# A change to a kernel

A Trainium2 kernel in raw Bass for eight cores. Each change is traced through the code before it is run; then its result is given, and at the end why.

## The inputs

From the reference program:

~~~python
D_MODEL = 1024
BATCH = 8
SEQ = 4096
DEPTH = 4
DEC_BATCH = 8
DEC_SEQ = 64
PAST_LEN = 2048
CHUNK = 64
D_MIX = D_MODEL
D_CONV = D_MIX // 2
D_POOL = D_MIX - D_CONV
CONV_WIDTH = 31
POOL_WINDOWS = (2, 4, 8, 16)
N_POOL_GROUPS = len(POOL_WINDOWS)
POOL_GROUP = D_POOL // N_POOL_GROUPS
MAX_POOL = max(POOL_WINDOWS)
D_FF = 4 * D_MODEL
PLE_DIM = 256
EPS = 1e-6
kernel_name = "hybrid_conv_pool_stream_step"
def setup_inputs(seed: int = 0) -> dict:
    key = jax.random.key(seed)
    ks = jax.random.split(key, 24)
    f32 = jnp.float32
    nrm = lambda k, s, sc: (jax.random.normal(k, s, f32) * sc).astype(f32)
    return {
        "x_prompt": nrm(ks[0], (BATCH, SEQ, D_MODEL), 1.0),
        "x_sample": nrm(ks[1], (DEC_BATCH, DEC_SEQ, D_MODEL), 1.0),
        "p_prompt": nrm(ks[2], (DEPTH, BATCH, SEQ, PLE_DIM), 1.0),
        "p_sample": nrm(ks[3], (DEPTH, DEC_BATCH, DEC_SEQ, PLE_DIM), 1.0),
        "cache_conv": nrm(ks[4], (DEPTH, DEC_BATCH, CONV_WIDTH - 1, D_CONV), 1.0),
        "cache_pool": nrm(ks[5], (DEPTH, DEC_BATCH, MAX_POOL - 1, D_POOL), 1.0),
        "w_in": nrm(ks[6], (DEPTH, D_MODEL, 2 * D_CONV + D_POOL), D_MODEL ** -0.5),
        "conv_w": nrm(ks[7], (DEPTH, CONV_WIDTH, D_CONV), CONV_WIDTH ** -0.5),
        "conv_b": nrm(ks[8], (DEPTH, D_CONV), 0.02),
        "ln_g": 1.0 + nrm(ks[9], (DEPTH, D_CONV), 0.05),
        "ln_b": nrm(ks[10], (DEPTH, D_CONV), 0.02),
        "pool_w": nrm(ks[11], (DEPTH, N_POOL_GROUPS, POOL_GROUP, POOL_GROUP), POOL_GROUP ** -0.5),
        "pool_scale": 1.0 + nrm(ks[12], (DEPTH, D_POOL), 0.05),
        "w_out": nrm(ks[13], (DEPTH, D_MIX, D_MODEL), D_MIX ** -0.5),
        "g_mix": 1.0 + nrm(ks[14], (DEPTH, D_MODEL), 0.05),
        "g_ffn": 1.0 + nrm(ks[15], (DEPTH, D_MODEL), 0.05),
        "g_ple": 1.0 + nrm(ks[16], (DEPTH, D_MODEL), 0.05),
        "w_ff1": nrm(ks[17], (DEPTH, D_MODEL, D_FF), D_MODEL ** -0.5),
        "w_ff2": nrm(ks[18], (DEPTH, D_FF, D_MODEL), D_FF ** -0.5),
        "w_ple": nrm(ks[19], (DEPTH, PLE_DIM, D_MODEL), PLE_DIM ** -0.5),
        "w_gate": nrm(ks[20], (DEPTH, D_MODEL, D_MODEL), D_MODEL ** -0.5),
        "g_final": 1.0 + nrm(ks[21], (D_MODEL,), 0.05),
    }
~~~

## The kernel

This version passes the check below. Parts that the changes do not touch are left out, as marked.

~~~python
# ... lines 1 to 5 stand in the diff
from concourse.bass_utils import run_bass_kernel_spmd
F32 = mybir.dt.float32
BF16 = mybir.dt.bfloat16
ALU = mybir.AluOpType
AF = mybir.ActivationFunctionType
AX = mybir.AxisListType
NCORES = 8
D = 1024
KD = D // 128
SEQ = 4096
DEC = 64
DEPTH = 4
# ... lines 18 to 21 left out
T = 512
NTILE = SEQ // T
UW = 2048
POOL_W = (2, 4, 8, 16)
P = 8
N = T // P
NS = DEC // P
NG = 32
CH = 16
NK = 5
NX = NK * P
SW = 8 * NX * CH
NV = 3 * KD + 4 * 3
C_GMIX, C_GFFN, C_GPLE, C_LG, C_LB, C_PS = 0, 8, 16, 24, 28, 32
C_GFIN = DEPTH * NV
# ... lines 37 to 58 stand in the diff
        self.names = tuple(names.split())
        self.last = tuple(last)
        self.count = 0
    def at(self, l, name):
        if name in self.last:
            return len(self.names) * DEPTH + self.last.index(name) + 1
        return len(self.names) * l + self.names.index(name) + 1
    def mark(self, inst, l, name):
        self.count += 1
# ... lines 68 to 86 stand in the diff
        return nc.dram_tensor(name, list(shape), F32, kind="ExternalInput").ap()
    def dout(name, shape):
        return nc.dram_tensor(name, list(shape), F32, kind="ExternalOutput").ap()
    def dscratch(name, shape):
        return nc.dram_tensor(name, list(shape), BF16, kind="Internal").ap()
    xp = din("xp", [NTILE, KD, 128, T]); xs = din("xs", [128, KD * DEC])
# ... lines 93 to 95 left out
    wall = din("wall", [DEPTH, NU, 128, UW]); swall = din("swall", [DEPTH, 4, 128, SW])
    pwall = din("pwall", [DEPTH, 128, 512])
    yp = dout("yp", [NTILE, KD, 128, T]); ys = dout("ys", [128, KD * DEC])
    ncp = dout("ncp", [DEPTH, 128, 4 * P * 4]); npp = dout("npp", [DEPTH, 128, 4 * P * 2])
# ... lines 100 to 105 stand in the diff
        def sem(name):
            return st.enter_context(nc.semaphore(name))
        x = [sb("x%d" % s, [128, KD, T], F32) for s in range(2)]
        h = [sb("h%d" % s, [128, KD, T], BF16) for s in range(2)]
        hid = sb("hid", [128, 32, T], BF16)
        ffr = [sb("ffr%d" % i, [128, UW], BF16) for i in range(NF)]
        mxr = [sb("mxr%d" % i, [128, UW], BF16) for i in range(NM)]
        plw = sb("plw", [128, UW], BF16)
        wpl = sb("wpl", [128, 512], BF16)
        smr = [sb("smr%d" % i, [128, SW], BF16) for i in range(2)]
        pt = sb("pt", [128, 2, T], BF16)
        c2 = sb("c2", [128, NG, 4 + N], BF16)
        cv = sb("cv", [128, 4, T], F32)
        cvg = cv.reshape([128, 8, 4, N])
        X = sb("X", [128, 4, T], F32)
# ... lines 121 to 123 left out
        sq0 = [sb("sqm%d" % i, [128, T], BF16) for i in range(4)]
# ... lines 125 to 150 left out
        pS = sb("pS", [128, 2, DEC], BF16)
        hcS = sb("hcS", [128, NG * 4], F32); huS = sb("huS", [128, 4, P, 2], F32); hoS = sb("hoS", [128, 4, P, 2], F32)
        bank = [st.enter_context(nc.psum_tensor("bank%d" % i, [128, 512], F32)) for i in range(8)]
        bkF, bkM, bkT, bkS = bank[0:3], bank[3:6], bank[6], bank[7]
# ... lines 155 to 160 stand in the diff
        pll = [sem("pll%d" % a) for a in range(2)]; wpll = [sem("wpll%d" % a) for a in range(2)]
        xl = [[sem("xl%d%d" % (s, i)) for i in range(2)] for s in range(2)]
        ptl = sem("ptl"); cmv = sem("cmv"); xmv = sem("xmv"); yst = [sem("yst%d" % i) for i in range(2)]
        tlo = sem("tlo"); npo = sem("npo")
        pF, pG, pW, pC, pL, pQ, pO = [sem("p" + n) for n in "FGWCLQO"]
        pT = {k: sem("pT" + k) for k in "mfgy"}
        aQ = {k: sem("aQ" + k) for k in "mfgy"}
        aR = {k: sem("aR" + k) for k in "mfgy"}
        aT, aGl, aU, aHc, aHu, aSc, aSu = [sem("a" + n) for n in ("T", "Gl", "U", "Hc", "Hu", "Sc", "Su")]
        aRl, aLq, aLm, aLr, aSi, aPm, aTl = [sem("a" + n) for n in ("Rl", "Lq", "Lm", "Lr", "Si", "Pm", "Tl")]
        dH = {k: sem("dH" + k) for k in "mfgy"}
        dF, dXG, dXO, dTP, dSq, dC, dTl, dCv = [sem("d" + n) for n in ("F", "XG", "XO", "TP", "Sq", "C", "Tl", "Cv")]
        dL2, dV, dSb, dMu, dPd, dPx = [sem("d" + n) for n in ("L2", "V", "Sb", "Mu", "Pd", "Px")]
        gA = {k: sem("gA" + k) for k in "mfgy"}
        gS1, gW, gMu, gWS = [sem("g" + n) for n in ("S1", "W", "Mu", "WS")]
        sxl, spl, shc, shu, scm, sxm, sst, sso, sys_ = [sem("s_" + n) for n in ("x", "p", "hc", "hu", "cm", "xm", "st", "so", "ys")]
        sPE, sACT, sDVE = sem("sPE"), sem("sACT"), sem("sDVE")
        tp = Steps(sPE, "st_m ln q st_f st_g ple", ("st_y",))
# ... lines 179 to 190 left out
        def ybuf(k):
            return cv[:, k, :] if k < 4 else X[:, k - 4, :]
# ... lines 193 to 198 left out
        def mx_gate(j, q):
            return mx_base(j) + q
        def mx_w(j, q):
            return mx_base(j) + (4 if j >= 1 else 0) + q
        def mx_o(j, q):
            return mx_base(j) + (10 if j >= 1 else 6) + q
        MX = []
        for j in range(-1, NI + 1):
            if j >= 1:
                MX += [(j - 1, U_G + q, pG, 16 * (j - 1) + 4 * (q + 1)) for q in range(4)]
# ... lines 209 to 219 stand in the diff
        FF_AT = load_counts([n // 32 for n in range(32 * NI)], NF)
# ... lines 221 to 259 stand in the diff
                n = 32 * j + f
# ... lines 261 to 274 stand in the diff
            if j + 1 < NI and f in p.c:
                n = 4 * (j + 1) + p.c.index(f)
                if n + 2 < 4 * NI and mine((n + 2) // 4):
                    e.wait_ge(pC, n + 1)
                    load_sm(e, n + 2)
            if 1 <= j < NI and f == p.g[1] + 1 and mine(j):
                e.wait_ge(pG, 16 * j)
                if sample_gate(j) is not None:
                    e.wait_ge(sPE, tp.at(sample_gate(j), "ple"))
                load_plw(e, j)
            if j + 2 < NI and f == p.q and mine(j + 2):
                e.wait_ge(pQ, 4 * (j + 2))
                if sample_mix(j) is not None:
                    e.wait_ge(sPE, tp.at(sample_mix(j), "q"))
                load_wpl(e, j + 2)
# ... lines 290 to 310 left out
        def ffbank_free(e, n):
# ... lines 312 to 316 left out
            else:
                e.wait_ge(dF, 8 * jp + op - 32 + 1)
        def pe(e):
            def stat(kind, n, buf):
                e.wait_ge(gA[kind], 7 * n + 7)
                e.matmul(bkT[:, 0:T], lhsT=ones_d[:, :], rhs=buf[:, 0:T], start=True, stop=True).then_inc(pT[kind], 1)
# ... lines 323 to 477 left out
            def pool_mm(j):
# ... lines 479 to 483 left out
                for g in range(4):
                    bk = mixbank(j, 32 + g)
                    mixbank_free(e, j, 32 + g)
                    e.matmul(bk[:, 0:T], lhsT=wpl[:, g * 128:(g + 1) * 128], rhs=h[s][:, 4 + g, :], start=True, stop=True).then_inc(pQ, 1)
# ... lines 488 to 493 left out
            def w_out(j, m):
# ... lines 495 to 500 left out
                if mm == 0:
                    e.wait_ge(mxl[MX_AT[n][0]][n % NM], 16 * MX_AT[n][1])
# ... lines 503 to 518 left out
            for j in range(-1, NI + 1):
                p = plan_of(j)
                mix = j + 1 < NI
                for f in range(32):
# ... lines 523 to 527 left out
                    if j >= 1:
                        if f == p.sg:
                            e.wait_ge(aR["f"], 2 * min(j + 1, NI))
                            stat("g", j - 1, sq1[1])
                            if sample_gate(j) is not None:
                                stat_s(sample_gate(j), "g")
                        if f in p.g:
                            for m in range(4):
                                gate(j, 4 * p.g.index(f) + m)
# ... lines 537 to 549 stand in the diff
                        if f in p.w:
                            for q in range(4):
                                w_in(j, 4 * p.w.index(f) + q)
# ... lines 553 to 565 left out
        def act(e):
            def square(kind, n, k, src):
                acc, sq = (acc1, sq1) if kind == "g" else (acc0, sq0)
                nb = len(sq)
                if k > nb:
                    e.wait_ge(gA[kind], 7 * n + k - nb)
                e.activation(out=acc[:, :] if k == 0 else sq[k % nb][:, :], in_=src, func=AF.Square).then_inc(aQ[kind], 1)
            def root(kind, n):
                r = r0
                e.wait_ge(pT[kind], n + 1)
                e.activation(out=r[:, :], in_=bkT[:, 0:T], func=AF.Ln, bias=epsb[:, 0:1]).then_inc(aR[kind], 1)
                e.wait_ge(aR[kind], 2 * n + 1)
                e.activation(out=r[:, :], in_=r[:, :], func=AF.Exp, scale=-0.5).then_inc(aR[kind], 1)
            def square_s(l, kind):
                ta.mark(e.activation(out=sqS[:, :, :], in_=xS[:, :, :], func=AF.Square), l, "sq_" + kind)
            def root_s(l, kind):
                e.wait_ge(sPE, tp.at(l, "st_" + kind))
# ... lines 583 to 593 left out
            def gate(j, m):
                i = j - 1
                e.wait_ge(pG, 16 * i + 2 * m + 1)
                if m >= 3:
                    e.wait_ge(dXG, 8 * i + m - 2)
# ... lines 599 to 608 stand in the diff
                e.wait_ge(pW, 12 * i + 2 * m + 1)
# ... lines 610 to 612 left out
            def halos(j):
                i = j + 1
                l, ti = layer_of(i), tile_of(i)
                if i >= 1:
# ... lines 617 to 623 stand in the diff
                e.activation(out=ub[:, :, :, 0:2], in_=hist_u[:, l, :, :, :], func=AF.Copy).then_inc(aHu, 1)
            def u_evict(j, m):
                i = j + 1
                e.wait_ge(pW, 12 * i + 9 + m)
                e.activation(out=ub[:, m, :, 2:2 + N], in_=phases(mixbank(j, 24 + m)[:, 0:T], N), func=AF.Copy).then_inc(aU, 1)
            def u_save(j):
                i = j + 1
                e.wait_ge(aU, 4 * i + 4)
                e.activation(out=hist_u[:, layer_of(i), :, :, :], in_=ub[:, :, :, N:N + 2], func=AF.Copy).then_inc(aSu, 1)
            def c_save(j):
                i = j + 1
                e.wait_ge(cmv, 128 * (i + 1))
                e.activation(out=hist_c[:, layer_of(i), :, :], in_=c2[:, :, N:N + 4], func=AF.Copy).then_inc(aSc, 1)
# ... lines 637 to 640 left out
            def ln_square(j, m):
                i = j + 1
                e.wait_ge(dCv, 4 * i + m + 1)
                e.activation(out=phases((tg[1], tg[2], acc0, r0)[m][:, :], N), in_=conv_out(m), func=AF.Square).then_inc(aLq, 1)
            def ln_root(j):
                i = j + 1
                e.wait_ge(pL, i + 1)
                e.activation(out=mn[:, :], in_=bkT[:, 0:N], func=AF.Copy).then_inc(aLm, 1)
                e.activation(out=m2[:, :], in_=bkT[:, 0:N], func=AF.Square).then_inc(aLm, 1)
# ... lines 650 to 653 left out
            def ln_root_s(l):
                e.wait_ge(sPE, tp.at(l, "ln"))
# ... lines 656 to 661 left out
            def silu(j, m):
                i = j + 1
                l = layer_of(i)
# ... lines 665 to 677 stand in the diff
                ta.mark(e.activation(out=tailS[:, :, :], in_=tailS[:, :, :], func=AF.Copy, scale=0.5), l, "tl")
                e.wait_ge(shc, 16 * (l + 1))
                ta.mark(e.activation(out=c2S[:, :, 0:4], in_=phases(hcS[:, :], 4), func=AF.Copy, scale=2.0), l, "hc")
# ... lines 681 to 687 stand in the diff
                if l:
# ... lines 689 to 692 left out
            for j in range(-1, NI + 1):
# ... lines 694 to 704 stand in the diff
                    if 0 <= j < NI and f >= 18 and f % 2 == 0:
                        k = (f - 18) // 2
                        e.wait_ge(dF, 8 * j + k + 1)
                        square("g", j, k, x[j % 2][:, k, :])
                    if j >= 1:
# ... lines 710 to 728 left out
                        if f == p.g[1] + 1:
                            gate_square(j, 7)
                            if sample_gate(j) == DEPTH - 1:
# ... lines 732 to 749 stand in the diff
                                    e.wait_ge(sxl, 16)
# ... lines 751 to 773 left out
                        if f in p.c:
# ... lines 775 to 777 left out
                            if f == p.c[3] and sample_mix(j) is not None:
                                ls = sample_mix(j)
                                e.wait_ge(sDVE, td.at(ls, "cv"))
                                ta.mark(e.activation(out=lqS[:, :, :], in_=cvS[:, :, :], func=AF.Square), ls, "lq")
                        if f == p.ln:
# ... lines 783 to 788 stand in the diff
                        if f == p.si:
# ... lines 790 to 809 left out
        def dve(e):
            def scale_rows(kind, n, s, l, gbase):
                r = r0
                e.wait_ge(aR[kind], 2 * n + 2)
                for k in range(KD):
                    e.scalar_tensor_tensor(out=ybuf(k) if kind == "y" else h[s][:, k, :], in0=ybuf(k) if kind == "y" else x[s][:, k, :],
                                           scalar=tcol(l, gbase, k), in1=r[:, :], op0=ALU.mult, op1=ALU.mult).then_inc(dH[kind], 1)
# ... lines 817 to 833 left out
            def ff_add(j, m):
                s = j % 2
                e.wait_ge(pF, 40 * j + 33 + m)
                e.tensor_tensor(out=x[s][:, m, :], in0=bkF[(40 * j + 32 + m) % 3][:, 0:T], in1=x[s][:, m, :], op=ALU.add).then_inc(dF, 1)
            def gate(j, m):
# ... lines 839 to 842 left out
                e.wait_ge(pG, 16 * i + 2 * m + 2)
# ... lines 844 to 856 stand in the diff
                if last:
                    l = layer_of(i)
                    if l and m == 0:
                        e.wait_ge(tlo, 16 * l)
                    e.scalar_tensor_tensor(out=tail[:, m, :, :], in0=phases(tg[m % 3][:, :], N)[:, :, N - 4:N], scalar=1.0,
                                           in1=phases(bk[:, 0:T], N)[:, :, N - 4:N], op0=ALU.add, op1=ALU.mult).then_inc(dTl, 1)
# ... lines 863 to 871 left out
                                               scalar=1.0, in1=phases(bkS[:, 256:512], NS)[:, :, NS - 4:NS], op0=ALU.add, op1=ALU.mult), l, "tl")
# ... lines 873 to 880 stand in the diff
                                       op0=ALU.mult, op1=ALU.add).then_inc(dCv, 1)
# ... lines 882 to 888 left out
            def pool_diff(j, g):
# ... lines 890 to 893 left out
                if g == 3:
                    e.wait_ge(pW, 12 * i + 12)
# ... lines 896 to 905 left out
            def pool_diff_s(l, g):
                s = pbS if g in (3, 0) else paS
                e.wait_ge(gWS, 19 * l + GW_END[g])
# ... lines 909 to 915 stand in the diff
                e.wait_ge(sDVE, td.at(l, "cv"))
                td.mark(e.tensor_reduce(out=sfS[:, 0:NS], in_=cvS.rearrange("p g n -> p n g"), axis=AX.X, op=ALU.add), l, "s1")
                e.wait_ge(sACT, ta.at(l, "lq"))
                td.mark(e.tensor_reduce(out=sfS[:, NS:2 * NS], in_=lqS.rearrange("p g n -> p n g"), axis=AX.X, op=ALU.add), l, "s2")
                e.wait_ge(sDVE, td.at(l, "s2"))
                td.mark(e.tensor_copy(out=s12S[:, :], in_=sfS[:, :]), l, "sc")
            def ln_apply(j):
# ... lines 923 to 925 left out
                e.tensor_tensor(out=m2[:, :], in0=bkT[:, N:2 * N], in1=m2[:, :], op=ALU.subtract).then_inc(dV, 1)
# ... lines 927 to 932 left out
                for m in (2, 3):
                    e.wait_ge(dSb, 4 * i + m + 1)
                    e.tensor_tensor(out=conv_out(m), in0=conv_out(m), in1=over(rs[:, :], 8, N),
                                    op=ALU.mult).then_inc(dMu, 1)
# ... lines 937 to 955 left out
            for g, w in enumerate(POOL_W):
                for pos in range(w - 1):
                    e.memset(invcnt[:, g, pos % P, pos // P:pos // P + 1], 1.0 / (pos + 1)).then_inc(dset, 1)
# ... lines 959 to 962 left out
            for j in range(-1, NI + 1):
                p = plan_of(j)
                mix = j + 1 < NI
                for f in range(32):
# ... lines 967 to 973 left out
                    if j >= 1:
# ... lines 975 to 981 left out
                        if f == p.g[1] + 1 and sample_gate(j) is not None:
                            l = sample_gate(j)
                            e.wait_ge(sPE, tp.at(l, "ple"))
                            td.mark(e.scalar_tensor_tensor(out=tS[:, :, :], in0=tS[:, :, :], scalar=1.0, in1=phases(bkS[:, 0:512], DEC),
                                                           op0=ALU.add, op1=ALU.mult), l, "tp")
                            e.wait_ge(sDVE, td.at(l, "tp"))
# ... lines 988 to 994 stand in the diff
                        i = j + 1
                        l = layer_of(i)
                        ls = sample_mix(j)
                        if f == p.sm:
# ... lines 999 to 1020 left out
                        if f == p.q and ls is not None:
                            e.wait_ge(sPE, tp.at(ls, "q"))
# ... lines 1023 to 1034 left out
        def pool(e):
# ... lines 1036 to 1088 left out
            def ln_add(j, m):
# ... lines 1090 to 1093 left out
                sum_ = phases(tg[0][:, :], N)
# ... lines 1095 to 1110 stand in the diff
            e.affine_select(out=v, in_=v, compare_op=ALU.is_ge, fill=0.0, base=0, pattern=[[-CH, P], [0, CH]],
                            channel_multiplier=1).then_inc(gset, 1)
            e.wait_ge(gset, 2)
            e.affine_select(out=v, in_=v, compare_op=ALU.is_ge, fill=0.0, base=CH - 1, pattern=[[CH, P], [0, CH]],
# ... lines 1115 to 1124 left out
            e.dma_start(out=pS[:, :, :], in_=psm[0].rearrange("k p t -> p k t")).then_inc(spl, 16)
# ... lines 1126 to 1130 left out
            for j in range(-1, NI + 1):
                p = plan_of(j)
# ... lines 1133 to 1162 stand in the diff
                                if k:
                                    add("m", i, k)
                        if f == p.w[2]:
                            tile_windows(j, 3)
                        if f == p.c[0]:
# ... lines 1168 to 1176 left out
                        if f == p.ln:
                            e.wait_ge(aLr, 2 * i + 2)
                            for m in (0, 1):
                                e.wait_ge(dSb, 4 * i + m + 1)
                                e.tensor_tensor(out=conv_out(m), in0=conv_out(m), in1=over(rs[:, :], 8, N),
                                                op=ALU.mult).then_inc(gMu, 1)
                            if sample_mix(j) is not None:
                                sample_windows(sample_mix(j))
                        if f in p.o:
                            for m in range(4):
                                k = 4 * p.o.index(f) + m
# ... lines 1188 to 1196 stand in the diff
            e.dma_start(out=cbt[:, :], in_=cbd[:, :]).then_inc(setup, 16)
# ... lines 1198 to 1200 left out
            for hh in range(2):
                load_x(1, hh)
            for j in range(-1, NI + 1):
                p = plan_of(j)
# ... lines 1205 to 1222 stand in the diff
                    if mix:
                        l = layer_of(i)
                        ls = sample_mix(j)
                        if f == p.w[1]:
                            e.wait_ge(dC, 4 * i + 4)
                            for b in range(P):
                                e.dma_start(out=c2[CH * b:CH * (b + 1), :, 4:4 + N],
                                            in_=cb[:, 0:4, b * N:(b + 1) * N]).then_inc(cmv, 16)
# ... lines 1231 to 1240 left out
                        if f == p.c[0]:
# ... lines 1242 to 1246 left out
                                    e.dma_start(out=huS.rearrange("p m a n -> p (m a n)"), in_=cpl[ls + 1]).then_inc(shu, 16)
                            if tile_of(i) == NTILE - 1:
# ... lines 1249 to 1266 stand in the diff
            e.wait_ge(sst, 16 * DEPTH)
# ... lines 1268 to 1280 left out
def inputs(x_prompt, x_sample, p_prompt, p_sample, cache_conv, cache_pool, w_in, conv_w, conv_b,
# ... lines 1282 to 1298 left out
    swall = sw.transpose(0, 3, 1, 2, 4, 5, 6).reshape(DEPTH, 4, 128, SW)
# ... lines 1300 to 1312 left out
    wall = np.stack(units, 1)
# ... lines 1314 to 1352 left out
~~~

## The check

Each version is built for the chip and then run in the instruction-level simulator with its race detector on. The run must end, and the outputs must be finite and agree with the reference within bounds. A version can fail by a data race, a semaphore race, a deadlock, NaN or inf, wrong values, a read of memory that it has not written, or a refusal by the build. The simulator fills memory that was never written with NaN and refuses most reads of bytes that still belong to an earlier tile. The race detector takes semaphore waits and drains, with what follows from them, as order. Queue order serves between TensorE's matmuls and transposes, except in the row-tile case below; on another engine it does not order a compute instruction's write after an earlier compute instruction's read, whatever the distance. It also counts as data races, when nothing orders them, two engines on one PSUM bank and 32-partition quadrant, reads included; two matmuls from different row tiles of one tiling mode into one bank and quadrant; and two Pool instructions in which different Q7 cores both read or both write the same 16 partitions, the cores being counted from each operand's start partition. A wait on an engine's compute instruction covers its earlier compute instructions. Most reads of SBUF or PSUM bytes last written under another tensor's name are refused, padding included.

## Change 1, to the kernel above

~~~diff
--- before.py
+++ after.py
@@ -1,5 +1,6 @@
 import collections
 import contextlib
+import itertools
 import numpy as np
 import concourse.bass as bass
 import concourse.mybir as mybir
@@ -37,22 +38,32 @@
 NCOL = C_GFIN + KD
 U_W, U_O, U_F1, U_F2, U_G, U_P, NU = 0, 6, 10, 26, 42, 46, 47
 CV = ((0, 6), (6, 4), (10, 4), (14, 4), (18, 4), (22, 4), (26, 4), (30, 4), (34, 4), (38, 4), (42, 5))
-CV_LAYERS = (1, 2, 3, 0)
 NI = NTILE * DEPTH
+ITEMS = [(t, l) for l in range(DEPTH) for t in range(NTILE)]
+INDEX = {it: i for i, it in enumerate(ITEMS)}
+FIRST = [min(i for i in range(NI) if ITEMS[i][1] == l) for l in range(DEPTH)]
+LEAVES = [i + 2 >= NI or ITEMS[i + 2][0] != ITEMS[i][0] for i in range(NI)]
+OUT_AT = list(itertools.accumulate(int(v) for v in LEAVES))
 NF = 5
 NM = 3
 GORD = (3, 2, 1, 0)
 GW_END = {3: 7, 2: 13, 1: 17, 0: 19}
+NCV = NU + 5
+CV_SLOT = {}
+for l_ in range(1, DEPTH):
+    t0_ = 32 * (FIRST[l_ - 1] + 1 if l_ > 1 else 1)
+    for n_ in range(NCV):
+        CV_SLOT[t0_ + n_ * 32 * 6 // NCV] = (l_, n_)
 class Plan:
     def __init__(self, kind):
         self.kind = kind
-        self.sg, self.g, self.sy, self.xq, self.sm = 1, (4, 5), -1, (), 7
-        self.w, self.c, self.ln, self.q, self.si, self.o, self.sf = (9, 10, 11), (12, 13, 14, 15), 16, 20, 21, (22, 23), 25
-        if kind == "first":
-            self.xq = (3, 4, 5, 6)
-        if kind == "reload":
-            self.sy, self.xq, self.sm = 7, (10, 11, 12, 13), 14
-            self.w, self.c, self.ln, self.q, self.si, self.o, self.sf = (16, 17, 18), (19, 20, 21, 22), 23, 26, 27, (28, 29), 31
+        self.sg, self.g, self.sy, self.xq, self.sm = 0, (3, 4), -1, (), 6
+        self.w, self.c, self.ln, self.q, self.si, self.o, self.sf = (8, 9, 10), (11, 12, 14, 15), 16, 20, 21, (22, 23), 25
+        if kind in ("first", "fresh", "result"):
+            self.xq, self.sm = (6, 7, 7, 8), 9
+            self.w, self.c, self.ln, self.q, self.si, self.o, self.sf = (11, 12, 13), (14, 15, 17, 18), 19, 23, 24, (25, 26), 28
+        if kind == "result":
+            self.sy = 6
 class Steps:
     def __init__(self, sem, names, last=()):
         self.sem = sem
@@ -68,19 +79,25 @@
         assert self.count == self.at(l, name), (name, l, self.count)
         inst.then_inc(self.sem, 1)
 def tile_of(i):
-    return 2 * (i // 8) + i % 2
+    return ITEMS[i][0]
 def layer_of(i):
-    return (i // 2) % DEPTH
+    return ITEMS[i][1]
 def plan_of(j):
     if j < 1:
         return Plan("first")
-    return Plan("reload" if layer_of(j - 1) == DEPTH - 1 else "normal")
+    if layer_of(j - 1) == DEPTH - 1:
+        return Plan("result")
+    return Plan("fresh" if LEAVES[j - 1] else "normal")
+def x_loads(i):
+    return sum(1 for k in range(i % 2, i + 1, 2) if k < 2 or LEAVES[k - 2])
+def results(i):
+    return sum(1 for k in range(i + 1) if ITEMS[k][1] == DEPTH - 1)
 def sample_mix(j):
-    return (j + 1) // 2 if j in (-1, 1, 3, 5) else None
+    return FIRST.index(j + 1) if j + 1 in FIRST else None
 def sample_gate(j):
-    return (j - 1) // 2 if j in (1, 3, 5, 7) else None
+    return FIRST.index(j - 1) if j - 1 in FIRST else None
 def sample_ff(j):
-    return j // 2 if j in (0, 2, 4, 6) else None
+    return FIRST.index(j) if j in FIRST else None
 def build_program():
     nc = bass.Bass("TRN2", target_bir_lowering=False)
     def din(name, shape):
@@ -100,6 +117,7 @@
     ncs = dout("ncs", [DEPTH, 128, 4 * P * 4]); nps = dout("nps", [DEPTH, 128, 4 * P * 2])
     wb = dscratch("wb", [DEPTH, NU, 128, UW]); swb = dscratch("swb", [DEPTH, 4, 128, SW])
     pwb = dscratch("pwb", [DEPTH, 128, 512])
+    xb = nc.dram_tensor("xb", [NTILE, KD, 128, T], F32, kind="Internal").ap()
     with contextlib.ExitStack() as st:
         def sb(name, shape, dt):
             return st.enter_context(nc.sbuf_tensor(name, list(shape), dt))
@@ -155,6 +173,8 @@
         setup = sem("setup"); ready = sem("ready"); dset = sem("dset"); gset = sem("gset")
         cvd = [[sem("cvd%d_%d" % (a, g)) for g in range(len(CV))] for a in range(2)]
         cvs = [sem("cvs%d" % a) for a in range(2)]; cvp = [sem("cvp%d" % a) for a in range(2)]
+        wff = [sem("wff%d" % i) for i in range(NF)]; wmx = [sem("wmx%d" % i) for i in range(NM)]
+        wsm = [sem("wsm%d" % i) for i in range(2)]; wpw = sem("wpw"); wpe = sem("wpe")
         ffl = [[sem("ffl%d%d" % (a, i)) for i in range(NF)] for a in range(2)]
         mxl = [[sem("mxl%d%d" % (a, i)) for i in range(NM)] for a in range(2)]
         sml = [[sem("sml%d%d" % (a, i)) for i in range(2)] for a in range(2)]
@@ -209,11 +229,12 @@
             if j + 1 < NI:
                 MX += [(j + 1, U_W + q, pW, 12 * (j + 1) + 2 * (q + 1)) for q in range(6)]
                 MX += [(j + 1, U_O + q, pO, 8 * (j + 1) + 2 * (q + 1)) for q in range(4)]
+        MX0 = [n for n, u in enumerate(MX) if u[0] == 0]
         def load_counts(items, nbuf):
             seen = collections.Counter()
             out = []
             for n, i in enumerate(items):
-                a = 0 if i < 2 else 1
+                a = 0 if i < 1 else 1
                 seen[(a, n % nbuf)] += 1
                 out.append((a, seen[(a, n % nbuf)]))
             return out
@@ -221,39 +242,84 @@
         MX_AT = load_counts([u[0] for u in MX], NM)
         SM_AT = load_counts([n // 4 for n in range(4 * NI)], 2)
         ONE_AT = load_counts(range(NI), 1)
-        def source(e, i, u):
+        def stored(e, sems, n):
+            e.wait_ge(sems[n % len(sems)], 16 * (n // len(sems) + 1))
+        def copied(e, i, u):
             l = layer_of(i)
-            if i < 2:
-                return wall[l, u]
-            if i in (2, 4, 6, 8):
+            if l and i == FIRST[l]:
                 g = [n for n, (u0, c) in enumerate(CV) if u0 <= u < u0 + c][0]
-                idx = CV_LAYERS.index(l)
-                e.wait_ge(cvd[idx % 2][g], 16 * CV[g][1] * (idx // 2 + 1))
-            return wb[l, u]
+                e.wait_ge(cvd[l % 2][g], 16 * CV[g][1] * ((l + 1) // 2))
         def load_ff(e, n):
             j, f = divmod(n, 32)
-            src = source(e, j, (U_F1 if f < 16 else U_F2 - 16) + f)
+            u = (U_F1 if f < 16 else U_F2 - 16) + f
+            if n - NF in range(32):
+                stored(e, wff, n - NF)
+            if j == 1:
+                stored(e, wff, f)
+            copied(e, j, u)
+            src = wall[0, u] if j == 0 else wb[layer_of(j), u]
             e.dma_start(out=ffr[n % NF][:, :], in_=src).then_inc(ffl[FF_AT[n][0]][n % NF], 16)
         def load_mx(e, n):
-            src = source(e, MX[n][0], MX[n][1])
+            i, u = MX[n][0:2]
+            if n >= NM and MX[n - NM][0] == 0:
+                stored(e, wmx, MX0.index(n - NM))
+            if i == 1:
+                stored(e, wmx, [MX[k][1] for k in MX0].index(u))
+            copied(e, i, u)
+            src = wall[0, u] if i == 0 else wb[layer_of(i), u]
             e.dma_start(out=mxr[n % NM][:, :], in_=src).then_inc(mxl[MX_AT[n][0]][n % NM], 16)
         def load_sm(e, n):
             i, m = divmod(n, 4)
             l = layer_of(i)
-            if i in (2, 4, 6, 8):
-                idx = CV_LAYERS.index(l)
-                e.wait_ge(cvs[idx % 2], 16 * 4 * (idx // 2 + 1))
-            src = swall[l, m] if i < 2 else swb[l, m]
-            e.dma_start(out=smr[n % 2][:, :], in_=src).then_inc(sml[SM_AT[n][0]][n % 2], 16)
+            if n - 2 in range(4):
+                stored(e, wsm, n - 2)
+            if i == 1:
+                stored(e, wsm, m)
+            if l and i == FIRST[l]:
+                e.wait_ge(cvs[l % 2], 16 * 4 * ((l + 1) // 2))
+            e.dma_start(out=smr[n % 2][:, :], in_=swall[0, m] if i == 0 else swb[l, m]).then_inc(sml[SM_AT[n][0]][n % 2], 16)
         def load_wpl(e, i):
             l = layer_of(i)
-            if i in (2, 4, 6, 8):
-                idx = CV_LAYERS.index(l)
-                e.wait_ge(cvp[idx % 2], 16 * (idx // 2 + 1))
-            e.dma_start(out=wpl[:, :], in_=pwall[l] if i < 2 else pwb[l]).then_inc(wpll[ONE_AT[i][0]], 16)
+            if i == 1:
+                e.wait_ge(wpw, 16)
+            if l and i == FIRST[l]:
+                e.wait_ge(cvp[l % 2], 16 * ((l + 1) // 2))
+            e.dma_start(out=wpl[:, :], in_=pwall[0] if i == 0 else pwb[l]).then_inc(wpll[ONE_AT[i][0]], 16)
         def load_plw(e, i):
-            src = source(e, i, U_P)
-            e.dma_start(out=plw[:, :], in_=src).then_inc(pll[ONE_AT[i][0]], 16)
+            if i == 1:
+                e.wait_ge(wpe, 16)
+            copied(e, i, U_P)
+            e.dma_start(out=plw[:, :], in_=wall[0, U_P] if i == 0 else wb[layer_of(i), U_P]).then_inc(pll[ONE_AT[i][0]], 16)
+        def used_units(j, f):
+            p = plan_of(j)
+            used = []
+            if j >= 1 and f in p.g:
+                used += [mx_gate(j, 2 * p.g.index(f) + q) for q in range(2)]
+            if j + 1 < NI and f in p.w:
+                used += [mx_w(j, 2 * p.w.index(f) + q) for q in range(2)]
+            if j + 1 < NI and f in p.o:
+                used += [mx_o(j, 2 * p.o.index(f) + q) for q in range(2)]
+            return used
+        def write_back(e, j, f):
+            p = plan_of(j)
+            if j == 0:
+                u = (U_F1 if f < 16 else U_F2 - 16) + f
+                e.wait_ge(ffl[0][f % NF], 16 * FF_AT[f][1])
+                e.dma_start(out=wb[0, u], in_=ffr[f % NF][:, :]).then_inc(wff[f % NF], 16)
+            for n in used_units(j, f):
+                if MX[n][0] == 0:
+                    e.wait_ge(mxl[0][n % NM], 16 * MX_AT[n][1])
+                    e.dma_start(out=wb[0, MX[n][1]], in_=mxr[n % NM][:, :]).then_inc(wmx[MX0.index(n) % NM], 16)
+            if j == -1 and f in p.c:
+                m = p.c.index(f)
+                e.wait_ge(sml[0][m % 2], 16 * SM_AT[m][1])
+                e.dma_start(out=swb[0, m], in_=smr[m % 2][:, :]).then_inc(wsm[m % 2], 16)
+            if j == -1 and f == p.q:
+                e.wait_ge(wpll[0], 16)
+                e.dma_start(out=pwb[0], in_=wpl[:, :]).then_inc(wpw, 16)
+            if j == 1 and f == p.g[0]:
+                e.wait_ge(pll[0], 16)
+                e.dma_start(out=wb[0, U_P], in_=plw[:, :]).then_inc(wpe, 16)
         def loads(e, j, f, mine):
             p = plan_of(j)
             if 0 <= j < NI:
@@ -261,14 +327,7 @@
                 if n + NF < 32 * NI and mine((n + NF) // 32):
                     e.wait_ge(pF, 40 * j + 2 * f + 2 if f < 16 else 40 * j + 33 + (f - 16) // 2)
                     load_ff(e, n + NF)
-            used = []
-            if j >= 1 and f in p.g:
-                used += [mx_gate(j, 2 * p.g.index(f) + q) for q in range(2)]
-            if j + 1 < NI and f in p.w:
-                used += [mx_w(j, 2 * p.w.index(f) + q) for q in range(2)]
-            if j + 1 < NI and f in p.o:
-                used += [mx_o(j, 2 * p.o.index(f) + q) for q in range(2)]
-            for n in used:
+            for n in used_units(j, f):
                 if n + NM < len(MX) and mine(MX[n + NM][0]):
                     e.wait_ge(MX[n][2], MX[n][3])
                     load_mx(e, n + NM)
@@ -537,13 +596,13 @@
                         if f == p.g[1] + 1 and sample_gate(j) is not None:
                             ple_s(sample_gate(j))
                         if f == p.sy:
-                            stat("y", tile_of(j - 1), sq0[3])
+                            stat("y", results(j - 1) - 1, sq0[3])
                             if sample_gate(j) is not None:
                                 stat_s(DEPTH - 1, "y")
                     if mix:
                         if f == p.sm:
-                            if p.kind == "reload":
-                                e.wait_ge(aR["y"], 2 * tile_of(j - 1) + 2)
+                            if p.kind == "result":
+                                e.wait_ge(aR["y"], 2 * results(j - 1))
                             stat("m", j + 1, sq0[3])
                             if sample_mix(j) is not None:
                                 stat_s(sample_mix(j), "m")
@@ -599,10 +658,12 @@
                 e.activation(out=tg[m % 3][:, :], in_=mixbank(j, 2 * m)[:, 0:T], func=AF.Tanh, scale=0.5).then_inc(aT, 1)
             def gate_square(j, k):
                 i = j - 1
+                if layer_of(i) < DEPTH - 1 and LEAVES[i]:
+                    return
                 e.wait_ge(dXG, 8 * i + k + 1)
                 if layer_of(i) == DEPTH - 1:
-                    square("y", tile_of(i), k, ybuf(k))
-                else:
+                    square("y", results(i) - 1, k, ybuf(k))
+                elif not LEAVES[i]:
                     square("m", j + 1, k, x[i % 2][:, k, :])
             def glu(j, m):
                 i = j + 1
@@ -617,7 +678,7 @@
                     e.wait_ge(pC, 4 * i)
                     e.wait_ge(pQ, 4 * i)
                 if ti >= 1:
-                    pi = i - 1 if i % 2 else i - 7
+                    pi = INDEX[(ti - 1, l)]
                     e.wait_ge(aSc, pi + 1)
                     e.wait_ge(aSu, pi + 1)
                 e.activation(out=c2[:, :, 0:4], in_=hist_c[:, l, :, :], func=AF.Copy).then_inc(aHc, 1)
@@ -665,13 +726,20 @@
                 e.wait_ge(xmv, 128 * (i + 1))
                 e.activation(out=h[i % 2][:, m, :], in_=X[:, m, :], func=AF.Silu, bias=tcol(l, C_LB, m),
                              scale=tcol(l, C_LG, m)).then_inc(aSi, 1)
+            def x_move(j):
+                i = j + 1
+                e.wait_ge(dMu, 2 * i + 2)
+                e.wait_ge(gMu, 2 * i + 2)
+                for a in range(P):
+                    e.dma_start(out=X[:, :, a * N:(a + 1) * N],
+                                in_=cv.reshape([128, 32, N])[CH * a:CH * (a + 1), :, :]).then_inc(xmv, 16)
             def pool_evict(j, g):
                 i = j + 1
                 e.wait_ge(pQ, 4 * i + g + 1)
                 e.activation(out=h[i % 2][:, 4 + g, :], in_=mixbank(j, 32 + g)[:, 0:T], func=AF.Copy,
                              scale=tcol(layer_of(i), C_PS, g)).then_inc(aPm, 1)
             def mix_s(l):
-                i = 2 * l
+                i = FIRST[l]
                 e.wait_ge(pW, 12 * i + 8)
                 ta.mark(e.activation(out=tS[:, 0:4, :], in_=phases(bkS[:, 0:256], DEC), func=AF.Tanh, scale=0.5), l, "tg")
                 e.wait_ge(sDVE, td.at(l, "tl"))
@@ -681,7 +749,7 @@
                 e.wait_ge(shu, 16 * (l + 1))
                 ta.mark(e.activation(out=ubS[:, :, :, 0:2], in_=huS[:, :, :, :], func=AF.Copy), l, "hu")
             def u_evict_s(l):
-                e.wait_ge(pW, 12 * 2 * l + 12)
+                e.wait_ge(pW, 12 * FIRST[l] + 12)
                 ta.mark(e.activation(out=ubS[:, :, :, 2:2 + NS], in_=bkS[:, 0:256].rearrange("p (m a n) -> p m a n", m=4, n=NS),
                                      func=AF.Copy), l, "u")
                 e.wait_ge(sACT, ta.at(l, "u"))
@@ -694,11 +762,12 @@
                 p = plan_of(j)
                 mix = j + 1 < NI
                 for f in range(32):
+                    if j >= 1 and f == 0:
+                        e.wait_ge(dF, 8 * (j - 1) + 8)
+                        square("g", j - 1, 7, x[(j - 1) % 2][:, 7, :])
                     if 0 <= j < NI and f < 16:
                         relu(j, f)
                     if j >= 1 and f == 0:
-                        e.wait_ge(dF, 8 * (j - 1) + 8)
-                        square("g", j - 1, 7, x[(j - 1) % 2][:, 7, :])
                         if sample_gate(j) is not None:
                             e.wait_ge(sDVE, td.at(sample_gate(j), "xf"))
                             square_s(sample_gate(j), "g")
@@ -732,18 +801,18 @@
                                 e.wait_ge(sDVE, td.at(DEPTH - 1, "xg"))
                                 square_s(DEPTH - 1, "y")
                         if f == p.sy:
-                            root("y", tile_of(j - 1))
+                            root("y", results(j - 1) - 1)
                             if sample_gate(j) is not None:
                                 root_s(DEPTH - 1, "y")
                     if mix:
                         i = j + 1
                         if f in p.xq:
                             for k in (2 * p.xq.index(f), 2 * p.xq.index(f) + 1):
-                                e.wait_ge(xl[i % 2][k // 4], 16 * (i // 8 + 1))
+                                e.wait_ge(xl[i % 2][k // 4], 16 * x_loads(i))
                                 square("m", i, k, x[i % 2][:, k, :])
                         if f == p.sm:
-                            if p.kind == "reload":
-                                e.wait_ge(dH["y"], 8 * tile_of(j - 1) + 8)
+                            if p.kind == "result":
+                                e.wait_ge(dH["y"], 8 * results(j - 1))
                             ls = sample_mix(j)
                             if ls is not None:
                                 if ls == 0:
@@ -783,6 +852,8 @@
                             ln_root(j)
                             if sample_mix(j) is not None:
                                 ln_root_s(sample_mix(j))
+                        if f == p.ln + 1:
+                            x_move(j)
                         if f == p.q:
                             for g in range(4):
                                 pool_evict(j, g)
@@ -844,13 +915,13 @@
                 e.scalar_tensor_tensor(out=t[:, :], in0=t[:, :], scalar=1.0, in1=mixbank(j, 2 * m + 1)[:, 0:T],
                                        op0=ALU.add, op1=ALU.mult).then_inc(dTP, 1)
                 e.wait_ge(dTP, 8 * i + m + 1)
-                dst = ybuf(m) if layer_of(i) == DEPTH - 1 else x[s][:, m, :]
+                dst = ybuf(m) if LEAVES[i] else x[s][:, m, :]
                 e.scalar_tensor_tensor(out=dst, in0=t[:, :], scalar=0.5, in1=x[s][:, m, :], op0=ALU.mult, op1=ALU.add).then_inc(dXG, 1)
             def glu(j, m):
                 i = j + 1
                 bk = mixbank(j, 17 + 2 * m)
-                if m == 0 and plan_of(j).kind == "reload":
-                    e.wait_ge(yst[1], 16 * (tile_of(j - 1) + 1))
+                if m == 0 and j >= 1 and LEAVES[j - 1]:
+                    e.wait_ge(yst[1], 16 * OUT_AT[j - 1])
                 e.wait_ge(aGl, 4 * i + m + 1)
                 e.wait_ge(pW, 12 * i + 2 * m + 2)
                 last = tile_of(i) == NTILE - 1
@@ -873,8 +944,8 @@
             def conv_evict(j, m):
                 i = j + 1
                 l = layer_of(i)
-                if m == 0 and plan_of(j).kind == "reload":
-                    e.wait_ge(yst[0], 16 * (tile_of(j - 1) + 1))
+                if m == 0 and j >= 1 and LEAVES[j - 1]:
+                    e.wait_ge(yst[0], 16 * OUT_AT[j - 1])
                 e.wait_ge(pC, 4 * i + m + 1)
                 bias = cbt[:, l * NG:(l + 1) * NG].rearrange("p (g m) -> p g m", m=4)[:, :, m:m + 1].to_broadcast([128, 8, N])
                 e.scalar_tensor_tensor(out=conv_out(m), in0=phases(mixbank(j, 28 + m)[:, 0:T], N), scalar=0.5, in1=bias,
@@ -909,7 +980,7 @@
                 td.mark(e.scalar_tensor_tensor(out=phases(hS[:, 4 + g, :], NS), in0=s[:, :, 2:2 + NS], scalar=1.0 / POOL_W[g],
                                                in1=ubS[:, g, :, 2:2 + NS], op0=ALU.mult, op1=ALU.subtract), l, "d%d" % g)
             def conv_evict_s(l):
-                e.wait_ge(pC, 4 * 2 * l + 4)
+                e.wait_ge(pC, 4 * FIRST[l] + 4)
                 bias = cbt[:, l * NG:(l + 1) * NG].rearrange("p (g o) -> p g o", o=1).to_broadcast([128, NG, NS])
                 td.mark(e.scalar_tensor_tensor(out=cvS[:, :, :], in0=phases(bkS[:, 0:256], NS), scalar=0.5, in1=bias,
                                                op0=ALU.mult, op1=ALU.add), l, "cv")
@@ -988,7 +1059,7 @@
                             td.mark(e.scalar_tensor_tensor(out=xS[:, :, :], in0=tS[:, :, :], scalar=0.5, in1=xS[:, :, :],
                                                            op0=ALU.mult, op1=ALU.add), l, "xg")
                         if f == p.sy:
-                            scale_rows("y", tile_of(j - 1), (j - 1) % 2, None, 0)
+                            scale_rows("y", results(j - 1) - 1, (j - 1) % 2, None, 0)
                             if sample_gate(j) is not None:
                                 scale_rows_s(DEPTH - 1, "y", None, 0)
                     if mix:
@@ -1095,16 +1166,15 @@
                 e.tensor_tensor(out=phases(sq0[1][:, :], N) if m == 3 else sum_, in0=conv_out(0) if m == 1 else sum_,
                                 in1=conv_out(m), op=ALU.add).then_inc(gS1, 1)
             def convert(l, n):
-                idx = CV_LAYERS.index(l)
                 if 6 <= n < 10:
-                    e.dma_start(out=swb[l, n - 6], in_=swall[l, n - 6]).then_inc(cvs[idx % 2], 16)
+                    e.dma_start(out=swb[l, n - 6], in_=swall[l, n - 6]).then_inc(cvs[l % 2], 16)
                     return
                 if n == 10:
-                    e.dma_start(out=pwb[l], in_=pwall[l]).then_inc(cvp[idx % 2], 16)
+                    e.dma_start(out=pwb[l], in_=pwall[l]).then_inc(cvp[l % 2], 16)
                     return
                 u = n if n < 6 else n - 5
                 g = [a for a, (u0, c) in enumerate(CV) if u0 <= u < u0 + c][0]
-                e.dma_start(out=wb[l, u], in_=wall[l, u]).then_inc(cvd[idx % 2][g], 16)
+                e.dma_start(out=wb[l, u], in_=wall[l, u]).then_inc(cvd[l % 2][g], 16)
             e.memset(ones_b[:, :], 1.0 / DC).then_inc(gset, 1)
             v = ones_b.rearrange("p (a c) -> p a c", c=CH)
             e.wait_ge(gset, 1)
@@ -1133,30 +1203,31 @@
                 mix = j + 1 < NI
                 i = j + 1
                 for f in range(32):
-                    loads(e, j, f, lambda n: n < 2)
-                    if 0 <= j < 8 and f < 26:
-                        convert(CV_LAYERS[j // 2], 26 * (j % 2) + f)
+                    loads(e, j, f, lambda n: n < 1)
+                    if 32 * j + f in CV_SLOT:
+                        convert(*CV_SLOT[32 * j + f])
                     if j >= 1 and f == 0:
                         add("g", j - 1, 7)
                     if 0 <= j < NI and f >= 20 and f % 2 == 0:
                         add("g", j, (f - 18) // 2)
                     if j >= 1:
-                        kind, n = ("y", tile_of(j - 1)) if layer_of(j - 1) == DEPTH - 1 else ("m", j + 1)
-                        if f == p.g[0]:
+                        kind, n = ("y", results(j - 1) - 1) if layer_of(j - 1) == DEPTH - 1 else ("m", j + 1)
+                        inner = layer_of(j - 1) == DEPTH - 1 or not LEAVES[j - 1]
+                        if inner and f == p.g[0]:
                             add(kind, n, 1)
                             add(kind, n, 2)
-                        if f == p.g[1]:
+                        if inner and f == p.g[1]:
                             for k in range(3, 7):
                                 add(kind, n, k)
-                        if f == p.g[1] + 1:
+                        if inner and f == p.g[1] + 1:
                             add(kind, n, 7)
                         if f == 8 and j < NI:
                             e.wait_ge(pG, 16 * j)
                             e.dma_start(out=pt[:, :, :], in_=pp[layer_of(j), tile_of(j)].rearrange("k p t -> p k t")).then_inc(ptl, 16)
-                            l = (j + 1) // 2
-                            if sample_gate(j) is not None and l < DEPTH:
-                                e.wait_ge(sPE, tp.at(l - 1, "ple"))
-                                e.dma_start(out=pS[:, :, :], in_=psm[l].rearrange("k p t -> p k t")).then_inc(spl, 16)
+                            l = sample_gate(j)
+                            if l is not None and l + 1 < DEPTH:
+                                e.wait_ge(sPE, tp.at(l, "ple"))
+                                e.dma_start(out=pS[:, :, :], in_=psm[l + 1].rearrange("k p t -> p k t")).then_inc(spl, 16)
                     if mix:
                         if f in p.xq:
                             for k in (2 * p.xq.index(f), 2 * p.xq.index(f) + 1):
@@ -1188,9 +1259,17 @@
                                 if k:
                                     add("f", i, k)
         def sp(e):
-            def load_x(ti, hh):
-                e.dma_start(out=x[ti % 2][:, 4 * hh:4 * hh + 4, :],
-                            in_=xp[ti][4 * hh:4 * hh + 4].rearrange("k p t -> p k t")).then_inc(xl[ti % 2][hh], 16)
+            def load_x(i, hh):
+                ti, l = ITEMS[i]
+                if l:
+                    e.wait_ge(yst[hh], 16 * OUT_AT[INDEX[(ti, l - 1)]])
+                src = xb if l else xp
+                e.dma_start(out=x[i % 2][:, 4 * hh:4 * hh + 4, :],
+                            in_=src[ti][4 * hh:4 * hh + 4].rearrange("k p t -> p k t")).then_inc(xl[i % 2][hh], 16)
+            def store_x(i, hh):
+                dst = yp if layer_of(i) == DEPTH - 1 else xb
+                e.dma_start(out=dst[tile_of(i)][4 * hh:4 * hh + 4].rearrange("k p t -> p k t"),
+                            in_=(cv, X)[hh][:, :, :]).then_inc(yst[hh], 16)
             for hh in range(2):
                 load_x(0, hh)
             e.dma_start(out=tab[:, :], in_=tabd[:, :]).then_inc(setup, 16)
@@ -1205,18 +1284,20 @@
                 mix = j + 1 < NI
                 i = j + 1
                 for f in range(32):
-                    loads(e, j, f, lambda n: n >= 2)
+                    write_back(e, j, f)
+                    loads(e, j, f, lambda n: n >= 1)
+                    if j >= 1 and LEAVES[j - 1] and f in p.g:
+                        hh = p.g.index(f)
+                        e.wait_ge(dXG, 8 * (j - 1) + 4 * hh + 4)
+                        if mix:
+                            load_x(j + 1, hh)
+                        if layer_of(j - 1) < DEPTH - 1:
+                            store_x(j - 1, hh)
                     if j >= 1 and layer_of(j - 1) == DEPTH - 1:
-                        ti = tile_of(j - 1)
-                        if mix and f in p.g:
-                            hh = p.g.index(f)
-                            e.wait_ge(dXG, 8 * (j - 1) + 4 * hh + 4)
-                            load_x(ti + 2, hh)
                         if f == p.sy + 1:
                             for hh in range(2):
-                                e.wait_ge(dH["y"], 8 * ti + 4 * hh + 4)
-                                e.dma_start(out=yp[ti][4 * hh:4 * hh + 4].rearrange("k p t -> p k t"),
-                                            in_=(cv, X)[hh][:, :, :]).then_inc(yst[hh], 16)
+                                e.wait_ge(dH["y"], 8 * (results(j - 1) - 1) + 4 * hh + 4)
+                                store_x(j - 1, hh)
                             if sample_gate(j) is not None:
                                 e.wait_ge(sDVE, td.at(DEPTH - 1, "y"))
                                 e.dma_start(out=ys[:, :], in_=xS.rearrange("p k n -> p (k n)")).then_inc(sys_, 16)
@@ -1249,18 +1330,13 @@
                                 e.wait_ge(aSu, i + 1)
                                 e.dma_start(out=npp[l], in_=hist_u[:, l, :, :, :].rearrange("p m a n -> p (m a n)")).then_inc(npo, 16)
                         if f == p.ln + 1:
-                            e.wait_ge(dMu, 2 * i + 2)
-                            e.wait_ge(gMu, 2 * i + 2)
-                            for a in range(P):
-                                e.dma_start(out=X[:, :, a * N:(a + 1) * N],
-                                            in_=cv.reshape([128, 32, N])[CH * a:CH * (a + 1), :, :]).then_inc(xmv, 16)
                             if ls is not None:
                                 e.wait_ge(sDVE, td.at(ls, "mu"))
                                 for a in range(P):
                                     e.dma_start(out=XS[:, :, a * NS:(a + 1) * NS],
                                                 in_=cvS[CH * a:CH * (a + 1), :, :]).then_inc(sxm, 16)
             for hh in range(2):
-                e.wait_ge(yst[hh], 16 * NTILE)
+                e.wait_ge(yst[hh], 16 * OUT_AT[-1])
             e.wait_ge(sys_, 16)
             e.wait_ge(tlo, 16 * DEPTH)
             e.wait_ge(npo, 16 * DEPTH)
~~~

### Trace

1. The diff, hunk by hunk.
- Header: adds `import itertools`. Replaces `CV_LAYERS` by `ITEMS`, `INDEX`, `FIRST`, `LEAVES`, `OUT_AT`, `CV_SLOT`; rewrites the slots in `Plan`.
- Helpers: `tile_of`, `layer_of`, `plan_of`, `x_loads`, `results`, and the `sample_*` functions.
- Adds the DRAM scratch `xb`, and the semaphores `wff`, `wmx`, `wsm`, `wpw`, `wpe`.
- Loads: `load_counts` splits at item 0/1. Loads of items from 1 on read bf16 scratch; `write_back` stores item 0's weights into that scratch from SBUF.
- PE: index of the "y" statistics and the wait on `aR["y"]`.
- ACT: `gate_square` filter, `halos` index, `x_move` moved from SP, square 7 moved ahead of `relu`, `xl` wait count.
- DVE: gate destination `ybuf` when the item leaves; waits on `yst`.
- Pool: conversion slots, `inner` filter on the adds, `pS` reload.
- SP: `load_x`/`store_x` by item, `write_back`, final `yst` count.

2. Item order. `ITEMS` runs layer outer, tile inner, so item i is tile i % 8 of layer i // 8; `FIRST` is [0, 8, 16, 24]. `LEAVES[i]` compares tiles i and i+2. For i = 0 that is tile 2 against 0; for i = 6 tile 0 against 6; items 30 and 31 are true by `i + 2 >= NI`. Every item therefore leaves, and `OUT_AT[i]` is i + 1. Every plan with j ≥ 1 is "fresh" or "result", and j = -1 and 0 are "first". The "normal" slots are never used.

3. Conversion slots. For l = 1, t0 is 32, and n * 192 // 52 runs 0, 3, 7, ... up to 188, so slots 32 to 220 (j = 1 to 6). For l = 2 they start at 288, for l = 3 at 544. Steps are at least 3, so no key collides. `cvd[l % 2]` targets: l = 1 waits one round on set 1, l = 2 one round on set 0, l = 3 two rounds on set 1, matching `((l + 1) // 2)`. The counts agree.

4. Is x replaced while it is still read? `gate` on DVE now writes `ybuf(m)` and reads `x[s][:, m, :]`. `load_x(j + 1, hh)` follows `e.wait_ge(dXG, 8 * (j - 1) + 4 * hh + 4)`, by which time the four reads of that half are complete. Slot (j + 1) % 2 equals (j - 1) % 2. For item 8, the first with l = 1, `yst[hh]` must reach 16, from item 0's store at j = 1. No circular wait there.

5. Can two stores on `yst` mix their increments? DVE's `glu` waits `yst[1]` and `conv_evict` waits `yst[0]` for `16 * OUT_AT[j - 1]` at each j, and the next store follows `dXG` increments that come later on DVE. One store is therefore complete before the next is issued.

6. `x_loads(i)` counts every k of i's parity up to i: 1 for items 0 and 1, 2 for 2 and 3, 16 for 31. The loads on `xl[i % 2]` are as many.

7. The squares of x by hand, at the first trip. At j = -1, `plan_of` gives "first", whose slots are now `self.xq, self.sm = (6, 7, 7, 8), 9`. ACT and Pool both run `if f in p.xq:` and then `for k in (2 * p.xq.index(f), 2 * p.xq.index(f) + 1)`. The loop over f meets each value once, and `index` returns the first position:
- f = 6: index 0, k = 0, 1.
- f = 7: index 1, k = 2, 3.
- f = 8: index 3, k = 6, 7.
Position 2 is never returned, so k = 4 and 5 are neither squared nor added. The former slots (3, 4, 5, 6) were distinct and gave all eight.

8. Is something else supplying k = 4 and 5? `gate_square` belongs to j ≥ 1; it also returns at once below the last layer since `LEAVES[i]` holds. Pool's other "m" adds sit under `if j >= 1` and need `inner`. At j = -1 nothing printed supplies them.

9. What waits on the missing adds? At f = 9, PE runs `stat("m", j + 1, sq0[3])`, that is n = 0, with `e.wait_ge(gA[kind], 7 * n + 7)`. It needs `gA["m"]` at 7, the count of adds for k = 1 to 7. Pool skips k = 0 by `if k:` and calls `add` for 1, 2, 3, 6, 7: five calls. The body of `add` is left out; with one increment per call, as the 7 implies, the value stops at 5. If `add` waits on `aQ["m"]` for its own k, Pool may stop earlier still, since ACT issues six squares rather than eight. Either way 7 is not reached.

10. Could later work lift the count? `root` waits `pT["m"]` at 1, which the blocked matmul would raise. DVE's `scale_rows` waits `aR["m"]` at 2, so h and w_in of item 0 never come. PE is in order and is stuck in trip j = -1. The next "m" squares, at j = 0, sit behind ACT's `root` for item 0, which needs PE. The circle does not open.

11. The remaining places, briefly. `write_back` at j = -1 waits for a load before storing, and later loads into a slot wait through `stored`. With NF = 5, load n = 5 waits `wff[0]` at 16, from the store of n = 0 that SP issues at j = 0. `x_move` on ACT keeps both waits, `dMu` and `gMu`. In "result", `sy` = 6 precedes `sm` = 9. None of these is reached before trip j = -1 stalls.

12. Weighing. The repeated 7 in `xq` drops two of eight row blocks on the very first trip, on any schedule, and PE's wait for seven adds cannot be met. Weights, conversions and stores trace cleanly so far as printed, and lie later. The build has no evident reason to refuse the code. The forecast is a hang in the first trip, with `gA["m"]` short of 7.

Verdict before the run: it deadlocks (chance of passing: 3 in 100).

### Result

The version deadlocked.

~~~text
DeadlockException: Deadlock detected!
simulate(): machine quiescent with 5 timeline(s) still parked — deadlock:
  Core 0: PE waits for PL, PL waits for ACT, ACT waits for PE.
  Core 0: PE is stuck at I-44 (EventSemaphore, just before kernel.py:381): gAm (Sem228) is 3 and must be >= 7. PL I-54693 (TensorTensor, kernel.py:1113) would add 1, but comes 2 instructions after I-54691, where PL is stuck; 156 more instructions would add to it.
  Core 0: PL is stuck at I-54691 (EventSemaphore, just before kernel.py:1113): aQm (Sem188) is 6 and must be >= 7. ACT I-40114 (Activation, kernel.py:631) would add 1, but comes 157 instructions after I-39957, where ACT is stuck; 185 more instructions would add to it.
  Core 0: ACT is stuck at I-39957 (EventSemaphore, just before kernel.py:635): pTm (Sem184) is 0 and must be >= 1. PE I-45 (Matmult, kernel.py:381) would add 1, but comes 1 instruction after I-44, where PE is stuck; 31 more instructions would add to it.
  Core 0: DVE is stuck at I-47383 (EventSemaphore, just before kernel.py:886): aRm (Sem192) is 0 and must be >= 2. ACT I-39958 (Activation, kernel.py:635) would add 1, but comes 1 instruction after I-39957, where ACT is stuck; 63 more instructions would add to it.
  Core 0: SP is stuck at I-58525 (EventSemaphore, just before kernel.py:312): mxl00 (Sem152) is 16 and must be >= 32. PL I-54699 (DMACopy, kernel.py:270) would add 16, but comes 8 instructions after I-54691, where PL is stuck; 3 more instructions would add to it.
~~~

## Trying a fix

Steps 7 to 9 found this fault: `p.xq.index(f)` never yields position 2. Pool added k = 1, 2, 3, so `gAm` is 3. Its add for k = 6 needs `aQm` at 7, but ACT issued six squares. The repair must give every position's pair.

~~~diff
--- before.py
+++ after.py
@@ -808,5 +808,5 @@
                         i = j + 1
                         if f in p.xq:
-                            for k in (2 * p.xq.index(f), 2 * p.xq.index(f) + 1):
+                            for k in [2 * q + r for q, slot in enumerate(p.xq) if slot == f for r in range(2)]:
                                 e.wait_ge(xl[i % 2][k // 4], 16 * x_loads(i))
                                 square("m", i, k, x[i % 2][:, k, :])
@@ -1231,5 +1231,5 @@
                     if mix:
                         if f in p.xq:
-                            for k in (2 * p.xq.index(f), 2 * p.xq.index(f) + 1):
+                            for k in [2 * q + r for q, slot in enumerate(p.xq) if slot == f for r in range(2)]:
                                 if k:
                                     add("m", i, k)
~~~

Slot 7 now gives k = 2, 3, 4, 5 on ACT and Pool, making eight squares and seven adds per item. Square 5 waits for add 1, which Pool issues in slot 6, so the longer slot adds no circle. The slot numbers stay as the change set them. The remaining risk is a fault beyond the first trip, in the weight stores or the x round trip through `xb`, part of which rests on unprinted lines. Chance of passing: 66 in 100.

The patched version passed the check.

The run confirms the cure in the simulator; the patched version was not run on a chip. The two loops take every position held by a slot, so blocks 4 and 5 return and the order otherwise stays as the change set it. Nothing of the change is given up. The other printed lookups of a slot by `index`, over `p.g`, `p.w`, `p.c` and `p.o`, meet distinct slots. Neither of the two hunks was tested alone.

## Why change 1 failed

The rule comes from the code: `p.xq.index(f)` gives the first position of a value, so each value must occur once. The same lines stand in the kernel that passed before; there the slots (3, 4, 5, 6) and (10, 11, 12, 13) were distinct.

A chip would hang too: the Trainium skill (Debugging Trainium Hangs) lists an unsatisfiable set of semaphore waits among the causes of a hang. No chip run shows it.

The trace in hindsight. Step 7 decided it, by running `index` over (6, 7, 7, 8).

- Step 9, "the value stops at 5": `gAm` stops at 3, because Pool parks before the fourth add. The step allowed an earlier stop; the body of `add` was left out.
- Step 11, "None of these is reached": SP is parked on `mxl00`, and on SP the printed waits on `mxl` are those of `write_back`, so it was reached.
- Step 5, "at each j": `glu` and `conv_evict` skip the wait below j = 1 and cannot run at j = 31, where `ITEMS[32]`, which both read, is out of range. The waits cover j = 1 to 30; the step did not close the order of the last two stores. The patched version passed with the race detector on, so no race was reported there.

The first result settles that nothing else supplied blocks 4 and 5. The pass bears out step 12 in placing no fault in the weights, conversions and stores, so far as the check sees.

To carry over. When a schedule tuple is edited so that two entries share a slot, check every loop that recovers the position with `index`: it returns only the first, and the work of the second entry disappears from the counts others wait for.
